# A change to a kernel

A Trainium2 kernel in Tile. Each change is traced through the code before it is run; then its result is given, and at the end why.

## The inputs

From the reference program:

~~~python
D_MODEL = 1024
BATCH = 1
SEQ = 512
DEPTH = 1
HEAD_DIM = 64
N_HEADS = 8
N_KV_HEADS = 2
GROUP = N_HEADS // N_KV_HEADS
WINDOW = 128
BLOCK = 128
ATTN_SCALE = HEAD_DIM ** -0.5
ATTN_WIDTH = N_HEADS * HEAD_DIM
KV_WIDTH = N_KV_HEADS * HEAD_DIM
CONV_GROUPS = 8
CONV_WIDTH = CONV_GROUPS * 64
CONV_K = 3
IN_WIDTH = ATTN_WIDTH + 2 * KV_WIDTH + 3 * CONV_WIDTH + 2 * D_MODEL
D_FF = 2816
FFN_CONV_K = 3
NORM_EPS = 1e-5
DEPTH_2 = 2
CHUNK = 64
MIX_WIDTH = D_MODEL
ATT_HEADS = 8
ATT_HEAD_DIM = 64
ATT_WIDTH = ATT_HEADS * ATT_HEAD_DIM
LEFT_CHUNKS = 8
BAND = (LEFT_CHUNKS + 1) * CHUNK
REL_CLIP = 256
RET_HEADS = 4
RET_HEAD_DIM = 128
RET_WIDTH = RET_HEADS * RET_HEAD_DIM
SPLIT_WIDTHS = (ATT_WIDTH, ATT_WIDTH, ATT_WIDTH, ATT_WIDTH,
                RET_WIDTH, RET_WIDTH, RET_WIDTH, RET_WIDTH)
IN_WIDTH_2 = sum(SPLIT_WIDTHS)
EPS = 1e-6
ROPE_BASE = 10000.0
NEG_INF = -1e30
_drawn_inputs = setup_inputs
def setup_inputs(seed=0):
    out = dict(first_inputs(seed))
    for name, value in second_inputs(seed + 1).items():
        if name != "x":
            out[name + "_2"] = value
    return out
def setup_inputs(seed=0):
    import zlib
    import numpy as np
    out = dict(_drawn_inputs(seed))
    spreads = {}
    factors = {'sinks': 7.599, 'ffn_norm': 2.922, 'rel_bias_2': 8.0, 'final_gain_2': 2.867}
    for name, (base, spread) in spreads.items():
        noise = np.random.default_rng([zlib.crc32(name.encode()), seed]).standard_normal(out[name].shape)
        drawn = base * np.exp(spread * noise) if base else spread * noise
        out[name] = __import__('jax').numpy.asarray(drawn.astype(out[name].dtype))
    for name, factor in factors.items():
        out[name] = (out[name] * factor).astype(out[name].dtype)
    return out
~~~

## The kernel

This version passes the check below. Parts that the changes do not touch are left out, as marked.

~~~python
from contextlib import ExitStack
import concourse.bass as bass
import concourse.tile as tile
from concourse import mybir
from concourse._compat import with_exitstack
from concourse.masks import make_identity
F32 = mybir.dt.float32
F32R = mybir.dt.float32r
I32 = mybir.dt.int32
AF = mybir.ActivationFunctionType
ALU = mybir.AluOpType
PSUM = bass.MemoryType.PSUM
P = 128
S = 512
NS = S // P
D = 1024
KD = D // P
HD = 64
GH = 4
# ... lines 20 to 22 left out
NEG = -1e30
EPS1 = 1e-5
EPS2 = 1e-6
LAYERS = 2
AH = 8
RH = 4
C_BIN = 0
C_G1 = C_BIN + 34
C_GF = C_G1 + KD
C_GL = C_GF + KD
# ... lines 33 to 35 left out
C_SINK = C_FW + 3 * 2 * NFF
C_FREQ = C_SINK + 8
# ... lines 38 to 59 left out
WID_K = (512, 384, 256, 128)
@with_exitstack
def block_kernel(ctx, tc, x, par, w_in, w_ab, w_cb, w_out, w_up, w_down, pos, w_in2, w_out2,
                 rel, fgain, mask, decay, out):
    nc = tc.nc
    V, A, T, G = nc.vector, nc.scalar, nc.tensor, nc.gpsimd
    cpool = ctx.enter_context(tc.tile_pool(name="cpool", bufs=1))
    wraw = ctx.enter_context(tc.tile_pool(name="wraw", bufs=3))
# ... lines 68 to 74 stand in the diff
    ps_sc = ctx.enter_context(tc.tile_pool(name="ps_sc", bufs=2, space=PSUM))
    ps_tp = ctx.enter_context(tc.tile_pool(name="ps_tp", bufs=1, space=PSUM))
    ps_pv = ctx.enter_context(tc.tile_pool(name="ps_pv", bufs=1, space=PSUM))
    def f32(ap):
        return ap.bitcast(F32)
    def hltile(name, dt=F32R, shape=(P, S)):
        return hl.tile(list(shape), dt, tag="hl", name=name)
    def wktile(name, shape=(P, S), dt=F32):
        return wk.tile(list(shape), dt, tag="wk", name=name)
    def mmtile():
        return ps_mm.tile([P, S], F32, tag="mm", name="mm")
    def sctile():
        return ps_sc.tile([P, S], F32, tag="sc", name="sc")
    def tptile():
        return ps_tp.tile([P, S], F32, tag="tp", name="tp")
    def pvtile():
        return ps_pv.tile([P, S], F32, tag="pv", name="pv")
    plan = []
    def plan_nk(w, k0, nk, n0, nn):
        plan.append((w, k0, nk, n0, nn))
    def plan_pair(w, n0, ks=((0, 4), (4, 8)), kbase=0, nn=256):
        for a, b in ks:
            plan_nk(w, kbase + a, b - a, n0, nn)
    PROJ1 = [("cc", 10), ("cx", 14), ("cb", 6), ("cc", 12), ("cx", 16), ("cb", 8)]
    GATES = [("ga", 18 + 2 * i) for i in range(4)] + [("gc", 26 + 2 * i) for i in range(4)]
    FF_K = {12: ((0, 4), (4, 8), (8, 12)), 10: ((0, 4), (4, 8), (8, 10))}
    for t in (0, 2, 4):
        plan_pair(w_in, t * P)
    for _, t in PROJ1:
        plan_pair(w_in, t * P)
    for _, t in GATES:
        plan_pair(w_in, t * P)
    for i in range(4):
        plan_pair(w_cb, i * 256, ((0, 4),))
    for i in range(4):
        plan_pair(w_ab, i * 256, ((0, 4),))
    for i in range(4):
        plan_pair(w_out, i * 256)
    for f0, f1 in HALVES:
        for j in range(f0, f1, 2):
            plan_pair(w_up, j * P)
            plan_pair(w_up, DFF + j * P)
        for i in range(4):
# ... lines 118 to 131 stand in the diff
            plan_nk(w, 0, 8, (20 + h) * P, P)
        for i in (28, 30):
            plan_pair(w, i * P)
        if l < LAYERS - 1:
            for i in range(4):
# ... lines 137 to 144 stand in the diff
    def load_to(n):
        while state["load"] < min(n, len(plan)):
            i = state["load"]
            w, k0, nk, n0, nn = plan[i]
            t = wraw.tile([P, nk, nn], F32, tag="raw", name="raw")
            nc.sync.dma_start(
                out=t, in_=w[k0 * P:(k0 + nk) * P, n0:n0 + nn].rearrange("(k p) n -> p k n", p=P)
            )
            raw_t[i] = t
            state["load"] += 1
    def split_to(n):
        while state["split"] < min(n, len(plan)):
            i = state["split"]
# ... lines 158 to 163 stand in the diff
            V.tensor_tensor(lo, t, f32(hi), op=ALU.subtract)
            split_t[i] = (hi, lo)
            state["split"] += 1
    def next_chunk(w, k0, n0):
        i = state["use"]
        assert plan[i][0] is w and plan[i][1] == k0 and plan[i][3] == n0, (i, plan[i][1:], k0, n0)
        split_to(i + 1 + SPLIT_AHEAD)
        load_to(i + 1 + LOAD_AHEAD)
        state["use"] += 1
        return split_t.pop(i)
    side = []
    def tick(n=1):
        for _ in range(n):
            while side:
                try:
                    next(side[0])
                    break
                except StopIteration:
                    side.pop(0)
    def drain_side():
        while side:
            tick()
    def mm3(ps, wt, n, kk, xs, first, last):
        hi, lo = wt
        for c, k in enumerate(kk):
            xh, xl = xs[k]
# ... lines 190 to 193 left out
    def proj_pair(w, n0, xs, evac, ks=((0, 4), (4, 8)), kbase=0):
        pss = [mmtile(), mmtile()]
        for c, (a, b) in enumerate(ks):
            wt = next_chunk(w, kbase + a, n0)
            for n in range(2):
                mm3(pss[n], wt, n, range(a, b), xs, c == 0, c == len(ks) - 1)
                if c == len(ks) - 1:
                    evac(n, pss[n])
                tick()
    def proj_one(w, n0, xs, evac):
        ps = mmtile()
        wt = next_chunk(w, 0, n0)
        hi, lo = wt
        for a in (0, 4):
            mm3(ps, (hi[:, a:a + 4], lo[:, a:a + 4]), 0, range(a, a + 4), xs, a == 0, a == 4)
# ... lines 209 to 211 left out
    def proj_tok(w, n0, xs, evac):
        pss = [mmtile() for _ in range(NS)]
        for k0 in range(0, KD, 2):
            hi, lo = next_chunk(w, k0, n0)
            for s in range(NS):
                ps = pss[s]
                for c in range(2):
                    k = k0 + c
                    xh, xl = xs[k]
                    a, b = xh[:, s * P:(s + 1) * P], xl[:, s * P:(s + 1) * P]
                    T.matmul(ps, lhsT=a, rhs=hi[:, c, :], start=k == 0, stop=False)
                    T.matmul(ps, lhsT=a, rhs=lo[:, c, :], start=False, stop=False)
                    T.matmul(ps, lhsT=b, rhs=hi[:, c, :], start=False, stop=k == KD - 1)
                if k0 == KD - 2:
# ... lines 226 to 247 stand in the diff
    G.memset(ones, 1.0)
    nsink = cpool.tile([P, 8], F32, name="nsink")
    mask_s = cpool.tile([P, 256], F32, name="mask_s")
    nc.scalar.dma_start(out=mask_s, in_=mask)
    def col(c, n=1):
        return par_s[:, c:c + n]
    def sum_squares(ssq, k, h, scale=1.0):
        if k == 0:
            A.activation(ssq, h, AF.Square, scale=scale)
        else:
# ... lines 258 to 305 stand in the diff
        xl = hltile("xl")
        A.activation(xh, xps[k], AF.Copy, scale=col(C_G1 + k))
# ... lines 308 to 316 stand in the diff
    KH, KL = {}, {}
    def dup_split(u, b, rows, names):
# ... lines 319 to 326 stand in the diff
            V.tensor_tensor(u, ps, R, op=ALU.mult)
            for e in range(2):
                r0, r1 = (0, 64) if e == 0 else (64, 0)
                q = hltile("qs")
                A.activation(q[r0:r0 + 64], u[r0:r0 + 64], AF.Identity, bias=b[r0:r0 + 64])
                V.scalar_tensor_tensor(q[r1:r1 + 64], u[r0:r0 + 64], b[r0:r0 + 64], f32(q[r0:r0 + 64]),
                                       op0=ALU.add, op1=ALU.subtract)
                QS[2 * t + e] = q
        return go
    def stack_k(u, b, key):
        for e in range(2):
            r0, r1 = (0, 64) if e == 0 else (64, 0)
            kh = hltile("kh")
            kl = hltile("kl")
            for r in (r0, r1):
                if b is None:
                    A.activation(kh[r:r + 64], u[r0:r0 + 64], AF.Copy)
                else:
                    A.activation(kh[r:r + 64], u[r0:r0 + 64], AF.Identity, bias=b[r0:r0 + 64])
# ... lines 346 to 353 left out
    def evac_kv1(n, ps):
        b = col(C_BIN + 4 + n)
        u = wktile("u")
        V.tensor_tensor(u, ps, R, op=ALU.mult)
# ... lines 358 to 361 left out
        A.activation(vt, u, AF.Identity, bias=b)
        tp = tptile()
        for s in range(NS):
            T.transpose(tp[:, s * P:(s + 1) * P], vt[:, s * P:(s + 1) * P], ident)
        for s in range(NS):
            src = tp[:, s * P:(s + 1) * P].rearrange("p (g d) -> p g d", d=HD)
# ... lines 368 to 371 left out
    def attention1():
        for g in range(2):
            for a in (2 * g, 2 * g + 1):
                attF[a] = hltile("attF", dt=F32)
            for n in range(NS):
                k0 = max(n - 1, 0)
                nk = n - k0 + 1
# ... lines 379 to 399 left out
                sums = sm.tile([P, GH], F32, tag="sums", name="sums")
                A.activation(es, es, AF.Exp)
                for j in range(GH):
                    A.activation(st[:, j, 0:w], st[:, j, 0:w], AF.Exp, bias=ngm[:, j:j + 1],
                                 accum_out=sums[:, j:j + 1])
# ... lines 405 to 411 left out
                for kk in range(nk):
                    tp = tptile()
# ... lines 414 to 441 left out
        A.activation(dst, u, AF.Copy, scale=col(base + 2 * stride + c))
# ... lines 443 to 446 left out
    def evac_conv(kind, t0):
        def go(n, ps):
            t = t0 + n
            b = col(C_BIN + t)
            u = hltile("cu", dt=F32)
            V.tensor_tensor(u, ps, R, op=ALU.mult)
            if kind == "cc":
                ccu[t - 10] = u
            elif kind == "cx":
                i = t - 14
                A.activation(u, u, AF.Identity, bias=b)
                c = ccu.pop(i)
                V.scalar_tensor_tensor(c, c, col(C_BIN + 10 + i), u, op0=ALU.add, op1=ALU.mult)
                taps(u, c, i, C_CW, 4)
                cvt[i] = u
            else:
                i = t - 6
                y = cvt.pop(i)
                V.scalar_tensor_tensor(y, u, b, y, op0=ALU.add, op1=ALU.mult)
                conv[i] = split_act(y, "cv")
        return go
    gate = {}
    def evac_gate(t0):
        def go(n, ps):
# ... lines 471 to 477 stand in the diff
        proj_pair(w_in, p * P, xn, evac_q1(p))
    proj_pair(w_in, 4 * P, xn, evac_kv1)
    side.append(attention1())
    for kind, t in PROJ1:
        proj_pair(w_in, t * P, xn, evac_conv(kind, t))
    drain_side()
    for kind, t in GATES:
        proj_pair(w_in, t * P, xn, evac_gate(t))
    merged = [None] * KD
# ... lines 487 to 501 stand in the diff
    for i in range(4):
        proj_pair(w_ab, i * 256, att1, evac_abranch(2 * i), ks=((0, 4),))
    def residual(gains, xs, also=None):
        def mk(t0):
            def go(n, ps):
# ... lines 507 to 534 stand in the diff
            taps(y, u, j + (NFF if is_val else 0), C_FW, 2 * NFF)
            if not is_val:
                A.activation(y, y, AF.Silu)
                gact[j] = y
            else:
                ga = gact.pop(j)
                V.tensor_tensor(ga, ga, y, op=ALU.mult)
                gff[j] = split_act(ga, "gf")
        return go
    hn2 = [None] * KD
    ev2 = residual(gl2, hn2, C_GL)
    ev1 = residual(None, None)
    for f0, f1 in HALVES:
# ... lines 548 to 617 stand in the diff
                src = ps[:, g * 256:(g + 1) * 256].rearrange("p (h d) -> p h d", d=HD)
                A.activation(t[:, :, 0, :], src, AF.Copy, scale=Rc[:, s:s + 1])
                V.scalar_tensor_tensor(t[:, :, 1, :], src, Rc[:, s:s + 1], f32(t[:, :, 0, :]),
                                       op0=ALU.mult, op1=ALU.subtract)
                VV[s, g] = t
# ... lines 623 to 634 stand in the diff
            def go(ps):
                u = wktile("u")
                V.tensor_tensor(u, ps, R, op=ALU.mult)
                stack_k(u, None, 2 * p)
# ... lines 639 to 645 stand in the diff
                T.matmul(o, lhsT=q[:, i * P:(i + 1) * P], rhs=kh[:, 0:WID_Q[i]], start=True, stop=False)
                T.matmul(o, lhsT=q[:, i * P:(i + 1) * P], rhs=kl[:, 0:WID_Q[i]], start=False, stop=True)
            def bias_max(o, i):
                V.tensor_tensor_reduce(
                    out=st[:, OFF_Q[i]:OFF_Q[i] + WID_Q[i]], in0=o, in1=tb[:, S - WID_Q[i]:S], scale=1.0,
                    scalar=-3e38, op0=ALU.add, op1=ALU.max, accum_out=mx[:, i:i + 1],
                )
            b0, b1 = sctile(), sctile()
            score(b0[:, 0:128], 0)
            score(b0[:, 128:512], 2)
            score(b1, 3)
            bias_max(b0[:, 0:128], 0)
            bias_max(b0[:, 128:512], 2)
            bias_max(b1, 3)
            yield
# ... lines 661 to 668 stand in the diff
            for i in range(NS):
                sl = st[:, OFF_Q[i]:OFF_Q[i] + WID_Q[i]]
                A.activation(sl, sl, AF.Exp, bias=ngm[:, i:i + 1], accum_out=sums[:, i:i + 1])
            rs = sm.tile([P, NS], F32, tag="rs", name="rs")
            V.reciprocal(rs, sums)
            for i in range(NS):
                sl = st[:, OFF_Q[i]:OFF_Q[i] + WID_Q[i]]
                V.tensor_scalar(sl, sl, rs[:, i:i + 1], None, op0=ALU.mult)
            yield
            yield
            pth = a5.tile([P, 1280], F32R, tag="a5", name="pth")
            ptl = a5.tile([P, 1280], F32R, tag="a5", name="ptl")
            def tr(o, j):
                for i in range(j, NS):
                    T.transpose(o[:, (i - j) * P:(i - j + 1) * P],
                                st[:, OFF_Q[i] + j * P:OFF_Q[i] + (j + 1) * P], ident)
            def ev(o, a, b):
                A.activation(pth[:, a:b], o, AF.Copy)
                V.tensor_tensor(ptl[:, a:b], o, f32(pth[:, a:b]), op=ALU.subtract)
            t0, t1 = tptile(), tptile()
# ... lines 689 to 693 left out
            yield
            t2 = tptile()
            tr(t2[:, 0:256], 2)
            ev(t2[:, 0:256], 1024, 1280)
            yield
            pv = pvtile()
            for j in range(NS):
                vv = VV[j, h // 4][:, h % 4, :, :].rearrange("p a d -> p (a d)")
                for n, src in enumerate((pth, ptl)):
                    T.matmul(pv[:, j * P:S], lhsT=vv, rhs=src[:, OFF_K[j]:OFF_K[j] + WID_K[j]],
                             start=j == 0 and n == 0, stop=j == NS - 1 and n == 1)
            r = 64 * (h % 2)
            tmp = wktile("ptmp")
# ... lines 707 to 718 stand in the diff
        def evac_rv(s, ps):
            h = hltile("rvh")
            lo = hltile("rvl")
            A.activation(h, ps, AF.Copy, scale=Rc[:, s:s + 1])
            V.scalar_tensor_tensor(lo, ps, Rc[:, s:s + 1], f32(h), op0=ALU.mult, op1=ALU.subtract)
            RV[s] = (h, lo)
        def evac_rot(dst, h):
            def go(ps):
                sw = wktile("sw")
                A.activation(sw[0:64], ps[64:128], AF.Copy)
                A.activation(sw[64:128], ps[0:64], AF.Copy)
                u = wktile("u")
                V.tensor_tensor(u, ps, CR, op=ALU.mult)
                V.tensor_tensor(sw, sw, SR, op=ALU.mult)
# ... lines 733 to 746 stand in the diff
            def score(o, j):
                for n, (a, b) in enumerate(((kh, qh), (kh, ql), (kl, qh))):
                    T.matmul(o, lhsT=a[:, j * P:(j + 1) * P], rhs=b[:, j * P:S], start=n == 0, stop=n == 2)
            def ev(o, j):
                sl = slice(OFF_K[j], OFF_K[j] + WID_K[j])
                V.tensor_tensor(au[:, sl], o, dec[:, 0:WID_K[j]], op=ALU.mult)
                A.activation(ah[:, sl], au[:, sl], AF.Copy)
                V.tensor_tensor(al[:, sl], au[:, sl], f32(ah[:, sl]), op=ALU.subtract)
            b0, b1 = sctile(), sctile()
            score(b0, 0)
            ev(b0, 0)
            score(b1[:, 0:384], 1)
            score(b1[:, 384:512], 3)
            ev(b1[:, 0:384], 1)
            ev(b1[:, 384:512], 3)
            yield
# ... lines 763 to 768 stand in the diff
            for j in range(NS):
                vh, vl = RV[j][0][:, h * P:(h + 1) * P], RV[j][1][:, h * P:(h + 1) * P]
                sl = slice(OFF_K[j], OFF_K[j] + WID_K[j])
                for n, (a, b) in enumerate(((vh, ah), (vh, al), (vl, ah))):
# ... lines 773 to 862 stand in the diff
    j = np.arange(2 * P)[None, :]
    dist = q + P - j
    mask = np.where((dist >= 0) & (dist < P), 0.0, NEG).astype(np.float32)
    p = np.arange(P)[:, None]
    t = np.arange(S)[None, :]
    lg = np.log1p(-np.exp2(-5.0 - np.arange(RH)))[:, None, None]
    dec = np.exp(np.abs(t - p)[None] * lg) * P ** -0.5
    dec = np.where((t < 64) & (p >= 64), 0.0, dec).astype(np.float32)
    freq = np.tile(np.array(ROT_FREQ, np.float32), 2)[:, None]
    return mask, dec, freq
def kernel(**inputs):
# ... lines 874 to 877 left out
    mask, dec, freq = _constants()
    def cols(v):
        return v.reshape(-1, P).T
# ... lines 881 to 919 left out
~~~

## The check

Each version is built for the chip and then run in the instruction-level simulator with its race detector on. The run must end, and the outputs must be finite and agree with the reference within bounds. A version can fail by a data race, a semaphore race, a deadlock, NaN or inf, wrong values, a read of memory that it has not written, or a refusal by the build. The simulator fills memory that was never written with NaN and refuses most reads of bytes that still belong to an earlier tile. Tile gives a tile its slot at its first write; tiles of one tag take their slots in the order in which the code first writes them, while other ready work may be reordered; a deadlock over slots is found when the kernel is built.

## Change 1, to the kernel above

~~~diff
--- before.py
+++ after.py
@@ -68,7 +68,7 @@
     wsp = ctx.enter_context(tc.tile_pool(name="wsp", bufs=3))
     hpool = ctx.enter_context(tc.tile_pool(name="hpool", bufs=1))
     hl = ctx.enter_context(tc.tile_pool(name="hl", bufs=48))
-    wk = ctx.enter_context(tc.tile_pool(name="wk", bufs=5))
+    wk = ctx.enter_context(tc.tile_pool(name="wk", bufs=6))
     a5 = ctx.enter_context(tc.tile_pool(name="a5", bufs=4))
     sm = ctx.enter_context(tc.tile_pool(name="sm", bufs=6))
     ps_mm = ctx.enter_context(tc.tile_pool(name="ps_mm", bufs=4, space=PSUM))
@@ -118,14 +118,14 @@
             plan_pair(w_down, i * 256, FF_K[f1 - f0], kbase=f0)
     for l in range(LAYERS):
         w = w_in2[l]
-        for i in (12, 14):
-            plan_pair(w, i * P)
-        for k0 in range(0, 8, 2):
+        for k0 in range(0, KD, 2):
             plan_nk(w, k0, 2, 8 * P, 512)
         for p in range(4):
             plan_nk(w, 0, 8, p * P, P)
             plan_nk(w, 0, 8, (4 + p) * P, P)
-        for k0 in range(0, 8, 2):
+            if p % 2:
+                plan_pair(w, (11 + p) * P)
+        for k0 in range(0, KD, 2):
             plan_nk(w, k0, 2, 24 * P, 512)
         for h in range(RH):
             plan_nk(w, 0, 8, (16 + h) * P, P)
@@ -137,8 +137,9 @@
                 plan_pair(w_out2[l], i * 256)
         else:
             for c in range(2):
-                for k0 in range(0, 8, 2):
+                for k0 in range(0, KD, 2):
                     plan_nk(w_out2[l], k0, 2, c * 512, 512)
+    resident = set(range(len(plan) - 4, len(plan)))
     raw_t, split_t = {}, {}
     state = dict(load=0, split=0, use=0)
     LOAD_AHEAD, SPLIT_AHEAD = 5, 2
@@ -158,6 +159,16 @@
             load_to(i + 1)
             _, _, nk, _, nn = plan[i]
             t = raw_t.pop(i)
+            if i in resident:
+                hi, lo = [], []
+                for k in range(nk):
+                    hi.append(hltile("wrh"))
+                    lo.append(hltile("wrl"))
+                    A.activation(hi[k], t[:, k, :], AF.Copy)
+                    V.tensor_tensor(lo[k], t[:, k, :], f32(hi[k]), op=ALU.subtract)
+                split_t[i] = (hi, lo)
+                state["split"] += 1
+                continue
             hi = wsp.tile([P, nk, nn], F32R, tag="whi", name="whi")
             lo = wsp.tile([P, nk, nn], F32R, tag="wlo", name="wlo")
             A.activation(hi, t, AF.Copy)
@@ -226,22 +237,23 @@
                     evac(s, ps)
                 if s % 2:
                     tick()
-    def split_act(src, name):
+    def split_act(src, name, scale=1.0):
         h = hltile(name + "h")
         lo = hltile(name + "l")
-        A.activation(h, src, AF.Copy)
-        V.tensor_tensor(lo, src, f32(h), op=ALU.subtract)
+        A.activation(h, src, AF.Copy, scale=scale)
+        if scale == 1.0:
+            V.tensor_tensor(lo, src, f32(h), op=ALU.subtract)
+        else:
+            V.scalar_tensor_tensor(lo, src, scale, f32(h), op0=ALU.mult, op1=ALU.subtract)
         return h, lo
     xt = []
     for s in range(NS):
         t = a5.tile([P, D], F32, tag="a5", name="xt")
         (nc.sync if s % 2 == 0 else nc.scalar).dma_start(out=t, in_=x[s * P:(s + 1) * P, :])
         xt.append(t)
-        if s == 1:
-            load_to(1)
-    load_to(2)
     par_s = cpool.tile([P, NPAR], F32, name="par_s")
     nc.scalar.dma_start(out=par_s, in_=par)
+    load_to(2)
     ident = cpool.tile([P, P], F32, name="ident")
     make_identity(nc, ident)
     ones = cpool.tile([P, P], F32, name="ones")
@@ -258,48 +270,42 @@
             sq = wktile("sq")
             A.activation(sq, h, AF.Square, scale=scale)
             G.tensor_tensor(ssq, ssq, sq, op=ALU.add)
-    def rsqrt_of(v, y, t):
-        A.activation(y, v, AF.Ln)
-        A.activation(y, y, AF.Exp, scale=-0.5)
-        V.tensor_tensor(t, y, y, op=ALU.mult)
-        V.scalar_tensor_tensor(t, t, -0.5, v, op0=ALU.mult, op1=ALU.mult)
-        V.scalar_tensor_tensor(y, t, 1.5, y, op0=ALU.add, op1=ALU.mult)
-    def use_exp_set():
-        A.preload_act_table_set("natural_log_exp_and_others")
-    def norm_bcast(ssq, n, eps, dst, pre=None):
-        ps = pvtile()
-        T.matmul(ps, lhsT=ones, rhs=ssq, start=True, stop=True)
-        v = wktile("nv")
-        t = wktile("nt")
-        mean_eps(v, ps, n, eps, pre)
-        rsqrt_of(v, dst, t)
-    def norm_cols(ssq, n, eps, dst, pre=None):
-        ps = tptile()
-        for s in range(NS):
-            T.matmul(ps[:, s:s + 1], lhsT=ssq[:, s * P:(s + 1) * P], rhs=ones[:, 0:1], start=True, stop=True)
-        v = sm.tile([P, NS], F32, tag="ncv", name="ncv")
-        t = sm.tile([P, NS], F32, tag="nct", name="nct")
-        mean_eps(v, ps[:, 0:NS], n, eps, pre)
-        rsqrt_of(v, dst, t)
-    def mean_eps(v, ps, n, eps, pre):
+    def rsqrt_rows(v, y):
+        t = sm.tile(list(v.shape), F32, tag="nt", name="nt")
+        V.tensor_scalar(y.bitcast(I32), v.bitcast(I32), -0.5, 1597463007.0, op0=ALU.mult, op1=ALU.add)
+        for _ in range(3):
+            V.tensor_tensor(t, y, y, op=ALU.mult)
+            V.scalar_tensor_tensor(t, t, -0.5, v, op0=ALU.mult, op1=ALU.mult)
+            V.scalar_tensor_tensor(y, t, 1.5, y, op0=ALU.add, op1=ALU.mult)
+    def norm_rows(total, n, eps, dst, pre=None):
+        v = sm.tile([P, NS], F32, tag="nv", name="nv")
         if pre is None:
-            V.tensor_scalar(v, ps, 1.0 / n, eps, op0=ALU.mult, op1=ALU.add)
+            V.tensor_scalar(v, total, 1.0 / n, eps, op0=ALU.mult, op1=ALU.add)
         else:
-            V.scalar_tensor_tensor(v, ps, 1.0 / n, pre, op0=ALU.mult, op1=ALU.mult)
+            V.scalar_tensor_tensor(v, total, 1.0 / n, pre, op0=ALU.mult, op1=ALU.mult)
             V.tensor_tensor(v, v, pre, op=ALU.mult)
             V.tensor_scalar(v, v, eps, None, op0=ALU.add)
+        rsqrt_rows(v, dst)
+    def token_sums(o, sq):
+        for s in range(NS):
+            T.matmul(o[:, s:s + 1], lhsT=sq[:, s * P:(s + 1) * P], rhs=ones[:, 0:1], start=True, stop=True)
+    def spread(o, rows):
+        for s in range(NS):
+            T.transpose(o[:, s * P:(s + 1) * P], rows[:, s:s + 1].to_broadcast([P, P]), ident)
     R = cpool.tile([P, S], F32, name="R")
-    Rq = cpool.tile([P, S], F32, name="Rq")
     Rc = cpool.tile([P, NS], F32, name="Rc")
-    ssq = cpool.tile([P, S], F32, name="ssq")
-    ssq2 = cpool.tile([P, S], F32, name="ssq2")
+    hb = cpool.tile([P, 2 * KD], F32, name="hb")
     gl2 = cpool.tile([P, KD], F32, name="gl2")
     hT = [hpool.tile([P, S], F32, tag=f"hT{k}", name=f"hT{k}") for k in range(KD)]
-    use_exp_set()
     xps = [mmtile(), mmtile(), mmtile(), sctile(), sctile(), tptile(), pvtile(), mmtile()]
     for s in range(NS):
         for k in range(KD):
             T.transpose(xps[k][:, s * P:(s + 1) * P], xt[s][:, k * P:(k + 1) * P], ident)
+    junk = wraw.tile([P, D], F32, tag="raw", name="junk")
+    tot = sm.tile([P, NS], F32, tag="tot", name="tot")
+    for s in range(NS):
+        A.activation(junk, xt[s], AF.Square, accum_out=tot[:, s:s + 1])
+    norm_rows(tot, D, EPS1, Rc)
     xn = []
     for k in range(KD):
         xh = hltile("xh")
@@ -308,9 +314,12 @@
         V.scalar_tensor_tensor(xl, xps[k], col(C_G1 + k), f32(xh), op0=ALU.mult, op1=ALU.subtract)
         V.tensor_copy(hT[k], xps[k])
         xn.append((xh, xl))
-    split_to(1)
-    for k in range(KD):
-        sum_squares(ssq, k, hT[k])
+        if k == 1:
+            split_to(1)
+    rps = sctile()
+    spread(rps, Rc)
+    V.tensor_copy(R, rps)
+    V.tensor_scalar(hb, col(C_BIN + 18, 2 * KD), 0.5, None, op0=ALU.mult)
     V.tensor_tensor(gl2, col(C_GL, KD), col(C_G2, KD), op=ALU.mult)
     V.tensor_scalar(nsink, col(C_SINK, 8), -1.0, None, op0=ALU.mult)
     QS = {}
@@ -319,8 +328,6 @@
         pass
     def evac_q1(p):
         def go(n, ps):
-            if p == 0 and n == 0:
-                norm_bcast(ssq, D, EPS1, R)
             t = p + n
             b = col(C_BIN + t)
             u = wktile("u")
@@ -471,7 +478,7 @@
             t = t0 + n
             u = hltile("gate", dt=F32)
             V.tensor_tensor(u, ps, R, op=ALU.mult)
-            A.activation(u, u, AF.Sigmoid, bias=col(C_BIN + t))
+            A.activation(u, u, AF.Tanh, scale=0.5, bias=hb[:, t - 18:t - 17])
             gate[t - 18] = u
         return go
     for p in (0, 2):
@@ -487,15 +494,15 @@
     def evac_cbranch(t0):
         def go(n, ps):
             g = gate[8 + t0 + n]
-            V.tensor_tensor(g, ps, g, op=ALU.mult)
+            V.scalar_tensor_tensor(g, g, 1.0, ps, op0=ALU.add, op1=ALU.mult)
         return go
     def evac_abranch(t0):
         def go(n, ps):
             t = t0 + n
             ga, gc = gate.pop(t), gate.pop(8 + t)
-            V.tensor_tensor(ga, ps, ga, op=ALU.mult)
+            V.scalar_tensor_tensor(ga, ga, 1.0, ps, op0=ALU.add, op1=ALU.mult)
             V.tensor_tensor(ga, ga, gc, op=ALU.add)
-            merged[t] = split_act(ga, "mg")
+            merged[t] = split_act(ga, "mg", 0.5)
         return go
     for i in range(4):
         proj_pair(w_cb, i * 256, conv, evac_cbranch(2 * i), ks=((0, 4),))
@@ -507,28 +514,56 @@
                 t = t0 + n
                 V.tensor_tensor(hT[t], ps, hT[t], op=ALU.add)
                 if gains is not None:
+                    if t == 0:
+                        sums["ssq"] = hltile("ssq", dt=F32)
+                        sums["ssq2"] = hltile("ssq2", dt=F32) if also is not None else None
                     xh = hltile("xh")
                     xl = hltile("xl")
                     A.activation(xh, hT[t], AF.Copy, scale=gains[:, t:t + 1])
                     V.scalar_tensor_tensor(xl, hT[t], gains[:, t:t + 1], f32(xh), op0=ALU.mult, op1=ALU.subtract)
                     xs[t] = (xh, xl)
-                    sum_squares(ssq, t, hT[t])
+                    sum_squares(sums["ssq"], t, hT[t])
                     if also is not None:
-                        sum_squares(ssq2, t, hT[t], col(also + t))
+                        sum_squares(sums["ssq2"], t, hT[t], col(also + t))
             return go
         return mk
+    sums = {}
     hn = [None] * KD
-    use_exp_set()
     ev = residual(col(C_GF, KD), hn)
     for i in range(4):
         proj_pair(w_out, i * 256, merged, ev(2 * i))
+    cosT = cpool.tile([P, S], F32, name="cosT")
+    sinT = cpool.tile([P, S], F32, name="sinT")
+    halfpi = cpool.tile([P, 1], F32, name="halfpi")
+    V.memset(halfpi, 1.5707963267948966)
+    def rotation_tables():
+        posi = wktile("posi", dt=I32)
+        nc.scalar.dma_start(out=posi, in_=pos.to_broadcast([P, S]))
+        ang = wktile("ang")
+        V.tensor_copy(ang, posi)
+        V.tensor_scalar(ang, ang, col(C_FREQ), None, op0=ALU.mult)
+        turns = wktile("turns")
+        V.tensor_scalar(turns, ang, 0.15915494309189535, 12582912.0, op0=ALU.mult, op1=ALU.add)
+        V.tensor_scalar(turns, turns, 12582912.0, None, op0=ALU.subtract)
+        for c in (6.28125, 0.0019350051879882812, 3.0199159819567e-07):
+            V.scalar_tensor_tensor(ang, turns, -c, ang, op0=ALU.mult, op1=ALU.add)
+        V.tensor_scalar(ang, ang, 3.1415925, -3.1415925, op0=ALU.min, op1=ALU.max)
+        A.activation(cosT, ang, AF.Abs)
+        A.activation(cosT, cosT, AF.Sin, scale=-1.0, bias=halfpi)
+        A.activation(sinT[0:64], ang[0:64], AF.Sin, scale=-1.0)
+        A.activation(sinT[64:128], ang[64:128], AF.Sin)
     gff = {}
     gact = {}
     def evac_up(j0, is_val):
         def go(n, ps):
             j = j0 + n
             if j == 0 and not is_val:
-                norm_bcast(ssq, D, EPS1, R)
+                ps2 = pvtile()
+                token_sums(ps2, sums["ssq"])
+                norm_rows(ps2[:, 0:NS], D, EPS1, Rc)
+                rps = tptile()
+                spread(rps, Rc)
+                V.tensor_copy(R, rps)
             u = wktile("u")
             y = wktile("y") if is_val else hltile("ga", dt=F32)
             V.tensor_tensor(u, ps, R, op=ALU.mult)
@@ -548,70 +583,72 @@
         for j in range(f0, f1, 2):
             proj_pair(w_up, j * P, hn, evac_up(j, False))
             proj_pair(w_up, DFF + j * P, hn, evac_up(j, True))
+            if j == 14:
+                rotation_tables()
         last = f1 == NFF
         xs = [gff.pop(f0 + k) for k in range(f1 - f0)]
         for i in range(4):
             proj_pair(w_down, i * 256, xs, (ev2 if last else ev1)(2 * i), ks=FF_K[f1 - f0], kbase=f0)
-    posi = wktile("posi", dt=I32)
-    nc.scalar.dma_start(out=posi, in_=pos.to_broadcast([P, S]))
-    ang = wktile("ang")
-    V.tensor_copy(ang, posi)
-    V.tensor_scalar(ang, ang, col(C_FREQ), None, op0=ALU.mult)
-    turns = wktile("turns")
-    V.tensor_scalar(turns, ang, 0.15915494309189535, 12582912.0, op0=ALU.mult, op1=ALU.add)
-    V.tensor_scalar(turns, turns, 12582912.0, None, op0=ALU.subtract)
-    for c in (6.28125, 0.0019350051879882812, 3.0199159819567e-07):
-        V.scalar_tensor_tensor(ang, turns, -c, ang, op0=ALU.mult, op1=ALU.add)
-    V.tensor_scalar(ang, ang, 3.1415925, -3.1415925, op0=ALU.min, op1=ALU.max)
-    cosT = cpool.tile([P, S], F32, name="cosT")
-    sinT = cpool.tile([P, S], F32, name="sinT")
-    halfpi = cpool.tile([P, 1], F32, name="halfpi")
-    V.memset(halfpi, 1.5707963267948966)
-    A.activation(cosT, ang, AF.Abs)
-    A.activation(cosT, cosT, AF.Sin, scale=-1.0, bias=halfpi)
-    A.activation(sinT[0:64], ang[0:64], AF.Sin, scale=-1.0)
-    A.activation(sinT[64:128], ang[64:128], AF.Sin)
     CR = cpool.tile([P, S], F32, name="CR")
     SR = cpool.tile([P, S], F32, name="SR")
     hcur = hn2
     for l in range(LAYERS):
         w = w_in2[l]
         strips = {}
-        def strip(h, l=l, strips=strips):
-            t = wk.tile([P, S], F32, tag="strip", name="strip", bufs=2)
-            nc.scalar.dma_start(out=t, in_=rel[l, h])
-            G.memset(t[0:64, S - 64:S], NEG)
-            strips[h] = t
-        ysil = {}
+        queue = [rel[l, h] for h in range(AH)] + [decay[h] for h in range(RH)]
+        def strip(queue=queue, strips=strips):
+            n = len(strips)
+            if n == len(queue):
+                return
+            t = wk.tile([P, S], F32, tag="strip", name="strip", bufs=3)
+            nc.scalar.dma_start(out=t, in_=queue[n])
+            if n < AH:
+                G.memset(t[0:64, S - 64:S], NEG)
+            strips[n] = t
+        ysil, gated = {}, {}
         y2 = [None] * KD
         VV = {}
         QS.clear(); KH.clear(); KL.clear()
-        use_exp_set()
-        def evac_silu(base, first):
+        def evac_silu(base):
             def go(n, ps):
-                if first and n == 0:
-                    if l == 0:
-                        norm_bcast(ssq, D, EPS1, R)
-                        norm_cols(ssq, D, EPS1, Rc)
-                        for t in range(KD):
-                            V.scalar_tensor_tensor(hT[t], hT[t], col(C_GL + t), R, op0=ALU.mult, op1=ALU.mult)
-                        rx = wktile("rx")
-                        norm_bcast(ssq2, D, EPS2, rx, pre=R)
-                        V.tensor_tensor(R, R, rx, op=ALU.mult)
-                        rxc = sm.tile([P, NS], F32, tag="rxc", name="rxc")
-                        norm_cols(ssq2, D, EPS2, rxc, pre=Rc)
-                        V.tensor_tensor(Rc, Rc, rxc, op=ALU.mult)
-                    else:
-                        norm_bcast(ssq, D, EPS2, R)
-                        norm_cols(ssq, D, EPS2, Rc)
-                    V.tensor_scalar(Rq, R, HD ** -0.5, None, op0=ALU.mult)
-                    V.tensor_tensor(CR, cosT, R, op=ALU.mult)
-                    V.tensor_tensor(SR, sinT, R, op=ALU.mult)
                 u = hltile("sil", dt=F32)
+                th = wktile("th")
                 V.tensor_tensor(u, ps, R, op=ALU.mult)
-                A.activation(u, u, AF.Silu)
+                A.activation(th, u, AF.Tanh, scale=0.5)
+                V.scalar_tensor_tensor(u, th, 1.0, u, op0=ALU.add, op1=ALU.mult)
                 ysil[base + n] = u
+                gate_out(base + n)
             return go
+        def gate_out(i):
+            if i in gated and i in ysil:
+                y, sil = gated.pop(i), ysil.pop(i)
+                V.tensor_tensor(y, y, sil, op=ALU.mult)
+                y2[i] = split_act(y, "y", 0.5)
+        def layer_norm():
+            r1 = None
+            o = tptile()
+            token_sums(o, sums["ssq"])
+            if l == 0:
+                token_sums(o[:, NS:2 * NS], sums["ssq2"])
+                r1 = sm.tile([P, NS], F32, tag="r1", name="r1")
+                norm_rows(o[:, 0:NS], D, EPS1, r1)
+                norm_rows(o[:, NS:2 * NS], D, EPS2, Rc, pre=r1)
+                V.tensor_tensor(Rc, Rc, r1, op=ALU.mult)
+            else:
+                norm_rows(o[:, 0:NS], D, EPS2, Rc)
+            o = pvtile()
+            spread(o, Rc)
+            A.activation(R, o, AF.Copy)
+            return r1
+        def end_of_first_block(r1):
+            o = tptile()
+            spread(o, r1)
+            rb = hltile("rb", dt=F32)
+            V.tensor_copy(rb, o)
+            yield
+            for t in range(KD):
+                V.scalar_tensor_tensor(hT[t], hT[t], col(C_GL + t), rb, op0=ALU.mult, op1=ALU.mult)
+                yield
         def evac_v(s, ps):
             for g in range(2):
                 t = hltile("vv2", shape=(P, AH // 2, 2, HD))
@@ -623,12 +660,13 @@
         def evac_q2(p):
             def go(ps):
                 u = wktile("u")
-                V.tensor_tensor(u, ps, Rq, op=ALU.mult)
+                V.tensor_tensor(u, ps, R, op=ALU.mult)
                 for e in range(2):
                     r0, r1 = (0, 64) if e == 0 else (64, 0)
                     q = hltile("qs")
-                    A.activation(q[r0:r0 + 64], u[r0:r0 + 64], AF.Copy)
-                    V.tensor_tensor(q[r1:r1 + 64], u[r0:r0 + 64], f32(q[r0:r0 + 64]), op=ALU.subtract)
+                    A.activation(q[r0:r0 + 64], u[r0:r0 + 64], AF.Copy, scale=HD ** -0.5)
+                    V.scalar_tensor_tensor(q[r1:r1 + 64], u[r0:r0 + 64], HD ** -0.5, f32(q[r0:r0 + 64]),
+                                           op0=ALU.mult, op1=ALU.subtract)
                     QS[2 * p + e] = q
             return go
         def evac_k2(p):
@@ -639,7 +677,7 @@
             return go
         def head_att(h, yu):
             q, kh, kl = QS.pop(h), KH.pop(h), KL.pop(h)
-            tb = strips.pop(h)
+            tb = strips[h]
             st = a5.tile([P, 1280], F32, tag="a5", name="st")
             mx = sm.tile([P, NS], F32, tag="mx", name="mx")
             def score(o, i):
@@ -661,8 +699,7 @@
             b2 = sctile()
             score(b2[:, 0:256], 1)
             bias_max(b2[:, 0:256], 1)
-            if h + 2 < AH:
-                strip(h + 2)
+            strip()
             ngm = sm.tile([P, NS], F32, tag="ngm", name="ngm")
             V.tensor_scalar(ngm, mx, -1.0, None, op0=ALU.mult)
             sums = sm.tile([P, NS], F32, tag="sums", name="sums")
@@ -707,12 +744,11 @@
             A.activation(tmp[r:r + 64], pv[64:128], AF.Copy)
             V.tensor_tensor(yu[r:r + 64], pv[0:64], tmp[r:r + 64], op=ALU.add)
             if h % 2:
-                sil = ysil.pop(h // 2)
-                V.tensor_tensor(sil, yu, sil, op=ALU.mult)
-                y2[h // 2] = split_act(sil, "y")
+                gated[h // 2] = yu
+                gate_out(h // 2)
             yield
         def pair_att(p):
-            yu = wk.tile([P, S], F32, tag="yu", name="yu", bufs=2)
+            yu = hltile("yu", dt=F32)
             for h in (2 * p, 2 * p + 1):
                 yield from head_att(h, yu)
         RQ, RK, RV = {}, {}, {}
@@ -733,14 +769,9 @@
                 V.tensor_tensor(u, u, sw, op=ALU.add)
                 dst[h] = split_act(u, "rot")
             return go
-        oret, decs = {}, {}
-        def dstrip(h):
-            t = wk.tile([P, S], F32, tag="strip", name="dstrip", bufs=2)
-            nc.scalar.dma_start(out=t, in_=decay[h])
-            decs[h] = t
         def head_ret(h):
             (qh, ql), (kh, kl) = RQ.pop(h), RK.pop(h)
-            dec = decs.pop(h)
+            dec = strips[AH + h]
             ah = a5.tile([P, 1280], F32R, tag="a5", name="ah")
             al = a5.tile([P, 1280], F32R, tag="a5", name="al")
             au = a5.tile([P, 1280], F32, tag="a5", name="au")
@@ -763,6 +794,7 @@
             b2 = sctile()
             score(b2[:, 0:256], 2)
             ev(b2[:, 0:256], 2)
+            strip()
             yield
             yield
             pv = pvtile()
@@ -773,90 +805,97 @@
                     T.matmul(pv[:, j * P:S], lhsT=a, rhs=b[:, sl], start=j == 0 and n == 0,
                              stop=j == NS - 1 and n == 2)
             sq = wktile("sq")
-            if h + 2 < RH:
-                dstrip(h + 2)
             o = hltile("oret", dt=F32)
             A.activation(sq, pv, AF.Square)
             V.tensor_copy(o, pv)
             yield
-            rr = wktile("rr")
-            norm_bcast(sq, P, EPS2, rr)
-            V.tensor_tensor(o, o, rr, op=ALU.mult)
-            oret[h] = o
-            yield
-        def ret_out(h):
-            sil = ysil.pop(4 + h)
-            o = oret.pop(h)
-            V.tensor_tensor(o, o, sil, op=ALU.mult)
-            y2[4 + h] = split_act(o, "y")
-        for i in range(2):
-            proj_pair(w, (12 + 2 * i) * P, hcur, evac_silu(2 * i, i == 0))
-            if i == 0:
-                strip(0)
-                strip(1)
-        use_exp_set()
+            rt = tptile()
+            token_sums(rt, sq)
+            rr = sm.tile([P, NS], F32, tag="rr", name="rr")
+            norm_rows(rt[:, 0:NS], P, EPS2, rr)
+            yield
+            rt = tptile()
+            spread(rt, rr)
+            V.tensor_tensor(o, o, rt, op=ALU.mult)
+            gated[4 + h] = o
+            gate_out(4 + h)
+            yield
+        for _ in range(3):
+            strip()
+        r1 = layer_norm()
         proj_tok(w, 8 * P, hcur, evac_v)
+        if r1 is not None:
+            side.append(end_of_first_block(r1))
         for p in range(4):
             proj_one(w, p * P, hcur, evac_q2(p))
             proj_one(w, (4 + p) * P, hcur, evac_k2(p))
             side.append(pair_att(p))
+            if p % 2:
+                proj_pair(w, (11 + p) * P, hcur, evac_silu(p - 1))
+        V.tensor_tensor(CR, cosT, R, op=ALU.mult)
+        V.tensor_tensor(SR, sinT, R, op=ALU.mult)
         proj_tok(w, 24 * P, hcur, evac_rv)
-        drain_side()
-        dstrip(0)
-        dstrip(1)
         for h in range(RH):
             proj_one(w, (16 + h) * P, hcur, evac_rot(RQ, h))
             proj_one(w, (20 + h) * P, hcur, evac_rot(RK, h))
             side.append(head_ret(h))
-        if l == LAYERS - 1:
-            htok = [hltile("htok", dt=F32) for _ in range(2 * NS)]
-            def to_tokens():
-                for s in range(NS):
-                    for c in range(2):
-                        tp = tptile()
-                        for k in range(4):
-                            T.transpose(tp[:, k * P:(k + 1) * P], hT[4 * c + k][:, s * P:(s + 1) * P], ident)
-                        A.activation(htok[2 * s + c], tp, AF.Copy)
-                        yield
-            side.append(to_tokens())
         for i in range(2):
-            proj_pair(w, (28 + 2 * i) * P, hcur, evac_silu(4 + 2 * i, False))
+            proj_pair(w, (28 + 2 * i) * P, hcur, evac_silu(4 + 2 * i))
         drain_side()
-        for h in range(RH):
-            ret_out(h)
         if l < LAYERS - 1:
-            use_exp_set()
             hnext = [None] * KD
             ev = residual(col(C_G2 + KD * (l + 1), KD), hnext)
             for i in range(4):
                 proj_pair(w_out2[l], i * 256, y2, ev(2 * i))
             hcur = hnext
+    w = w_out2[LAYERS - 1]
     fg = a5.tile([P, D], F32, tag="a5", name="fg")
     nc.scalar.dma_start(out=fg, in_=fgain.to_broadcast([P, D]))
-    use_exp_set()
     fss = sm.tile([P, 2, NS], F32, tag="fss", name="fss", bufs=1)
-    def evac_final(c):
-        def go(s, ps):
-            t = htok[2 * s + c]
-            V.tensor_tensor(t, ps, t, op=ALU.add)
-            sq = wktile("sq")
-            A.activation(sq, t, AF.Square, accum_out=fss[:, c, s:s + 1])
-            if c == 0:
-                return
-            v = sm.tile([P, 1], F32, tag="fv", name="fv")
-            r = sm.tile([P, 1], F32, tag="fr", name="fr")
-            q = sm.tile([P, 1], F32, tag="fq", name="fq")
-            V.tensor_tensor(v, fss[:, 0, s:s + 1], fss[:, 1, s:s + 1], op=ALU.add)
-            V.tensor_scalar(v, v, 1.0 / D, EPS2, op0=ALU.mult, op1=ALU.add)
-            rsqrt_of(v, r, q)
-            for e in range(2):
-                th = htok[2 * s + e]
-                V.scalar_tensor_tensor(th, th, r, fg[:, e * 512:(e + 1) * 512], op0=ALU.mult, op1=ALU.mult)
-                (nc.sync if e else nc.scalar).dma_start(
-                    out=out[s * P:(s + 1) * P, e * 512:(e + 1) * 512], in_=th)
-        return go
-    for c in range(2):
-        proj_tok(w_out2[LAYERS - 1], c * 512, y2, evac_final(c))
+    def mm_tok(ps, s, k, hi, lo):
+        xh, xl = y2[k]
+        a, b = xh[:, s * P:(s + 1) * P], xl[:, s * P:(s + 1) * P]
+        T.matmul(ps, lhsT=a, rhs=hi, start=k == 0, stop=False)
+        T.matmul(ps, lhsT=a, rhs=lo, start=False, stop=False)
+        T.matmul(ps, lhsT=b, rhs=hi, start=False, stop=k == KD - 1)
+    def add_residual(ps, c, s):
+        for k in range(4):
+            T.matmul(ps[:, k * P:(k + 1) * P], lhsT=hT[4 * c + k][:, s * P:(s + 1) * P], rhs=ident,
+                     start=False, stop=False)
+    pss = [mmtile() for _ in range(NS)]
+    outs = []
+    for k0 in range(0, KD, 2):
+        hi, lo = next_chunk(w, k0, 0)
+        for s in range(NS):
+            for c in range(2):
+                mm_tok(pss[s], s, k0 + c, hi[:, c, :], lo[:, c, :])
+            if k0 == 2:
+                add_residual(pss[s], 0, s)
+            if k0 == KD - 2:
+                sq = wktile("sq")
+                A.activation(sq, pss[s], AF.Square, accum_out=fss[:, 0, s:s + 1])
+                t = hltile("t", dt=F32)
+                V.tensor_tensor(t, pss[s], fg[:, 0:512], op=ALU.mult)
+                outs.append(t)
+    wts = [next_chunk(w, k0, 512) for k0 in range(0, KD, 2)]
+    for s in range(NS):
+        ps = sctile() if s % 2 else mmtile()
+        for k in range(KD):
+            mm_tok(ps, s, k, wts[k // 2][0][k % 2], wts[k // 2][1][k % 2])
+            if k == 3:
+                add_residual(ps, 1, s)
+        sq = wktile("sq")
+        A.activation(sq, ps, AF.Square, accum_out=fss[:, 1, s:s + 1])
+        v = sm.tile([P, 1], F32, tag="fv", name="fv")
+        rr = sm.tile([P, 1], F32, tag="fr", name="fr")
+        V.tensor_tensor(v, fss[:, 0, s:s + 1], fss[:, 1, s:s + 1], op=ALU.add)
+        V.tensor_scalar(v, v, 1.0 / D, EPS2, op0=ALU.mult, op1=ALU.add)
+        rsqrt_rows(v, rr)
+        t, t2 = outs[s], hltile("t", dt=F32)
+        V.scalar_tensor_tensor(t2, ps, rr, fg[:, 512:1024], op0=ALU.mult, op1=ALU.mult)
+        A.activation(t, t, AF.Copy, scale=rr)
+        nc.sync.dma_start(out=out[s * P:(s + 1) * P, 512:1024], in_=t2)
+        nc.scalar.dma_start(out=out[s * P:(s + 1) * P, 0:512], in_=t)
 def _constants():
     import numpy as np
     q = np.arange(P)[:, None]
~~~

### Trace

1. The diff, in order.
 - `wk` goes from 5 to 6 buffers.
 - The plan moves the chunks at columns 12 and 14 behind p=1 and p=3. The last four chunks become `resident`.
 - `split_to` puts resident chunks in tag `hl`, and `split_act` gains a scale.
 - The start-up order of `par_s` and `load_to` changes.
 - `rsqrt_rows`, `norm_rows`, `token_sums` and `spread` replace the Ln/Exp norms. `Rq`, `ssq` and `ssq2` leave `cpool`; `hb` and `junk` arrive.
 - Sigmoid and Silu (in layers 2) become Tanh forms.
 - The sums of squares move to `hl`, and the rotation tables move to j=14.
 - Strips get 3 buffers and one queue of 12, and `yu` moves to `hl`.
 - The mid-layer `drain_side()` goes.
 - The final projection adds its residual through the PE.

2. Chunk order. For p=1 the plan gives column (11+1)=12, and for p=3 it gives 14. The use `proj_pair(w, (11 + p) * P, ...)` stands behind `proj_one` of the same p. Bases p-1 = 0 and 2 give `ysil` 0..3, and the later pairs give 4..7. The assert on `plan[i]` holds.

3. Resident chunks. With N entries, use N-6 calls `split_to(N-3)`, which splits N-4 first. Each makes 2 `wrh` and 2 `wrl` of [128,512], 16 tiles in all. Live in `hl` at the end are y2 16, weights 16, `outs` 4 and up to 4 `t2`, so 40 of 48. Index `wts[k // 2][0][k % 2]` picks a whole tile, which matches the lists.

4. Start. Eight transposed banks use mm 4, sc 2, tp 1 and pv 1. `junk` takes the third `raw` slot beside two loads and has 1024 floats, the same as [P,4,256]. `rps = sctile()` needs `xps[3]` released, and its readers `xh`, `xl` and `hT` stand earlier. `R` is written before any evac reads it. `hb` covers bias columns 18..33, and gate slice t-18 runs 0..15.

5. Is the rsqrt guess accurate? Bits near 1e9 pass through fp32 and round to about 64 units, which is harmless in a seed. The expression is 1597463007 - 0.5·bits. From a seed error near 3.4 %, three Newton steps give about 0.17 %, 5e-6, then fp32 rounding. The mean plus eps is positive. With `pre`, v = total/n·pre·pre + eps, the same formula as before. Accurate enough.

6. `token_sums` contracts 128 partitions against `ones[:, 0:1]`, one complete start/stop matmul per column. Several starts in one bank clear only bits, and nothing accumulates there; the Trainium skill's page on PSUM says the data stay. `spread` feeds a zero-step free dimension to a transpose, so out[i,j] = rows[j], the required broadcast. The partition step remains one row. Neither shape breaks a stated rule.

7. Tanh algebra. sigmoid(x) = 0.5(1+tanh(x/2)). The gate uses scale 0.5 and bias 0.5·b, then (g+1)·ps for both branches, and `split_act(ga, "mg", 0.5)`. Silu gives u(1+tanh(u/2)), halved in `split_act(y, "y", 0.5)`. Both agree. The low part subtracts from the scaled source, so the split agrees too. For q, `HD ** -0.5` appears in both high and low, replacing `Rq`.

8. Sums of squares. At t=0 `sums["ssq"]` is made before its first write. `head_att` has its own local `sums`, so the dict is not shadowed in `residual`, `evac_up` or `layer_norm`. In layer 0 `ssq2` comes from `ev2`, and in layer 1 only `ssq` is read. `end_of_first_block` scales `hT` while nothing else reads it before `drain_side()`, and `hn2` was taken from the unscaled value as before.

9. Rotation. Halves of lengths 12 and 10 (keys of `FF_K`, starts by 2) reach j=14. `cosT`, `sinT` and `halfpi` exist beforehand. Three `wk` tiles of six suffice. `CR` and `SR` are written before `evac_rot` runs.

10. Strips. Three are loaded first; each head calls `strip()` after its last `bias_max` or `ev`. Head 0 loads entry 3 into entry 0's slot, all of whose readers stand earlier. Head 7 loads entry 10, retention head 0 loads entry 11, and after that `n == len(queue)` returns. Only n<8 gets the mask memset. This closes.

11. Can `hl` deadlock with the drain gone? Lines 209-211 hide how often `proj_one` ticks; take one per half as the slow case. Layer 0 spends 9 ticks on `end_of_first_block`. `head_att` has 6 segments, and its q/k tiles are last read in segment 2. At RV: hcur 16, VV 8, four heads of q/k 12, sil and y2 5, `yu` 1, so 42 before RV and 50 after its 8. That is above 48 in code order, but waiting heads' score matmuls need no `hl` slot of their own, so they can release q/k early.

12. The worst place is the last rotations. hcur 16, y2 6, sil 1, VV 4, RV 8, RQ/RK 16 make 51 with all q/k read. Retention head 0's scores write `au` only, and `b0`, `b1` and `b2` drain through it. With head 7's `pth` and `ptl` holding two of four `a5` slots, `au` and `ah` still fit, so RQ0/RK0 (4 tiles) leave: 47, then `sil` 48. Then head 6's `yu` wants a 49th.

13. Does step 12 lock? The 16 hcur tiles are last read by the matmuls of the columns 28 and 30 pairs. These need at most 3 of 4 `mm` banks while one waits for evacuation, and weights from `wsp`, not `hl`. They are ready work, so hcur leaves and `yu` gets a slot. Nothing they need lies behind `yu`. Layer 1 starts attention earlier and is lighter. A faster hidden tick only helps.

14. FFN peak: hn 16, gff 24, `ga` 2, so 42. The last down: gff 20, hn2 16, sums 2, so 38. `w_out2` of layer 0: 16+16+1.

15. Final bank. The k=0 `start=True` matmul writes all 512 columns, so later `start=False` matmuls of `add_residual` accumulate. `hT`-slice transposed times identity gives tokens by features, block k at k·P, with `4 * c + k`. `stop` falls at k=7, after the residual. `fss` columns are written before the add. `t` gets fg then rr, and `t2` both at once.

16. SBUF: +2 KiB `wk`, +2 strip, -4 `yu`, -6 in `cpool`, and small tags. It shrinks.

17. Forecast: no certain fault appears. The riskiest new access is `yu = hltile("yu", dt=F32)` under full `hl`. It closes because the `evac_silu(4 + 2 * i)` projections can release hcur without an `hl` slot. The residual doubt is slot order and the zero-step transpose operand. The version should pass.

Verdict before the run: it passes the check (chance of passing: 75 in 100).

### Result

The version passed the check.

## Why change 1 passed

A near version read memory that it had not written, or went out of bounds:

~~~text
RuntimeError: Attempt to read data for sbuf tensor CR_5193 (id: 777) accessed memory that's uninitialized
~~~

From that version to this one:

~~~diff
--- before.py
+++ after.py
@@ -833,11 +833,10 @@
             if p % 2:
                 proj_pair(w, (11 + p) * P, hcur, evac_silu(p - 1))
+        V.tensor_tensor(CR, cosT, R, op=ALU.mult)
+        V.tensor_tensor(SR, sinT, R, op=ALU.mult)
         proj_tok(w, 24 * P, hcur, evac_rv)
         for h in range(RH):
             proj_one(w, (16 + h) * P, hcur, evac_rot(RQ, h))
             proj_one(w, (20 + h) * P, hcur, evac_rot(RK, h))
-            if h == 0:
-                V.tensor_tensor(CR, cosT, R, op=ALU.mult)
-                V.tensor_tensor(SR, sinT, R, op=ALU.mult)
             side.append(head_ret(h))
         for i in range(2):
~~~

`evac_rot` reads the tables in `V.tensor_tensor(u, ps, CR, op=ALU.mult)` and `V.tensor_tensor(sw, sw, SR, op=ALU.mult)`. Before the change, the first `evac_silu` of each layer filled them. That block is gone, and the silu pairs now stand later.

The new writes, `V.tensor_tensor(CR, cosT, R, op=ALU.mult)` and its `SR` twin, stand ahead of `proj_tok(w, 24 * P, hcur, evac_rv)` and so ahead of both `evac_rot` calls of h = 0. Their own inputs exist: `cosT` and `sinT` come from `rotation_tables()` at j == 14, and `R` comes from `layer_norm()` in each layer.

The near version made the same two writes under `if h == 0:`, after both `proj_one` calls of that trip. In layer 0 the evacuation of rotation head 0 therefore read `CR` before anything had written it, and the message names `CR_5193` as uninitialized. `SR` was exposed in the same way, but the run stopped at `CR`. In layer 1, head 0 would have used layer 0's factors (not run).

The deciding rule comes from the code and the message: dependencies follow the order in which accesses are written, so a later write cannot serve an earlier read.

On a chip. No chip run of this version is shown, and a pass in the simulator leaves that open.

The trace in hindsight. The forecast was right. The deciding clause is in step 9, "`CR` and `SR` are written before `evac_rot` runs"; it is true, but no write line is quoted, and step 17 puts the risk in `yu`.

Step 12 is false in "Retention head 0's scores write `au` only": `ev` also writes `ah` and `al`, so three `a5` tiles are first written there. The sum 16 + 6 + 1 + 4 + 8 + 16 = 51 recounts correctly.

Steps 11 to 13 assume a tick rate from left-out lines and a guessed schedule. The pass settles both doubts of step 17 for the checker: slot order, and the zero-step transpose operand. It does not confirm the assumed occupancy.

To carry over. When a change moves the write of a shared table out of an evacuation callback, find the first callback that reads it, in the first layer and the first loop trip, and check that the new write stands before the projection call that runs that callback.
